# A change to a kernel

A Trainium2 kernel in Tile. Each change is traced through the code before it is run; then its result is given, and at the end why.

## The inputs

From the reference program:

~~~python
D_MODEL = 2048
BATCH = 1
SEQ = 256
DEPTH = 1
DEC_BATCH = 1
DEC_SEQ = 32
PAST_LEN = 256
CHUNK = 64
Q_BLOCK = 128
HEAD_DIM = 128
SELF_WIDTH = 1536
DIFF_HEADS = SELF_WIDTH // (2 * HEAD_DIM)
DIFF_VDIM = 2 * HEAD_DIM
SB_HEADS = SELF_WIDTH // HEAD_DIM
MEM_HEADS = 4
MEM_WIDTH = MEM_HEADS * HEAD_DIM
MIX_WIDTH = SELF_WIDTH + MEM_WIDTH
N_MEM = 256
IN_WIDTH = 3 * SELF_WIDTH + MEM_WIDTH
N_BUCKETS = 32
MAX_DISTANCE = 128
PEER_HEADS = 8
PEER_QDIM = 256
N_KEYS = 128
N_EXPERTS = N_KEYS * N_KEYS
PEER_TOPK = 16
PEER_BLOCK = 256
N_MIXERS = 2
N_DIFF = (DEPTH + 1) // 2
ALPHA = (2 * DEPTH) ** 0.25
BETA = (8 * DEPTH) ** -0.25
LN_EPS = 1e-5
kernel_name = "hybrid_diffattn_stickbreak_peer_stream_step"
_drawn_inputs = setup_inputs
def setup_inputs(seed: int = 0) -> dict:
    key = jax.random.key(seed)
    ks = jax.random.split(key, 20)
    def nrm(k, shape, scale):
        return jax.random.normal(k, shape, jnp.float32) * scale
    return {
        "x_prompt": nrm(ks[0], (BATCH, SEQ, D_MODEL), 1.0),
        "x_sample": nrm(ks[1], (DEC_BATCH, DEC_SEQ, D_MODEL), 1.0),
        "cache_self_k": nrm(ks[2], (DEPTH, DEC_BATCH, PAST_LEN, SELF_WIDTH), 1.0),
        "cache_self_v": nrm(ks[3], (DEPTH, DEC_BATCH, PAST_LEN, SELF_WIDTH), 1.0),
        "cache_mem_k": nrm(ks[4], (DEPTH, DEC_BATCH, N_MEM, MEM_HEADS, HEAD_DIM), 1.0),
        "cache_mem_v": nrm(ks[5], (DEPTH, DEC_BATCH, N_MEM, MEM_HEADS, HEAD_DIM), 1.0),
        "mem_prompt": nrm(ks[6], (BATCH, N_MEM, D_MODEL), 1.0),
        "w_in": nrm(ks[7], (DEPTH, D_MODEL, IN_WIDTH), D_MODEL ** -0.5),
        "w_o": nrm(ks[8], (DEPTH, MIX_WIDTH, D_MODEL), BETA * MIX_WIDTH ** -0.5),
        "w_mem_k": nrm(ks[9], (DEPTH, D_MODEL, MEM_WIDTH), D_MODEL ** -0.5),
        "w_mem_v": nrm(ks[10], (DEPTH, D_MODEL, MEM_WIDTH), D_MODEL ** -0.5),
        "rel_bias_table": nrm(ks[11], (N_BUCKETS, DIFF_HEADS), 0.5),
        "diff_lambda": nrm(ks[12], (N_DIFF, 4, HEAD_DIM), 0.1),
        "diff_subln_g": 1.0 + nrm(ks[13], (N_DIFF, DIFF_VDIM), 0.02),
        "ln_g": 1.0 + nrm(ks[14], (DEPTH, 2, D_MODEL), 0.02),
        "ln_b": nrm(ks[15], (DEPTH, 2, D_MODEL), 0.02),
        "peer_w_q": nrm(ks[16], (DEPTH, D_MODEL, PEER_HEADS * PEER_QDIM), D_MODEL ** -0.5),
        "peer_sub_keys": nrm(ks[17], (DEPTH, PEER_HEADS, 2, N_KEYS, PEER_QDIM // 2), (PEER_QDIM // 2) ** -0.5),
        "peer_u": nrm(ks[18], (DEPTH, N_EXPERTS, D_MODEL), D_MODEL ** -0.5),
        "peer_v": nrm(ks[19], (DEPTH, N_EXPERTS, D_MODEL), BETA * PEER_HEADS ** -0.5),
    }
def setup_inputs(seed=0):
    import zlib
    import numpy as np
    out = dict(_drawn_inputs(seed))
    spreads = {}
    factors = {'diff_subln_g': 5.358, 'cache_mem_k': 4.225, 'cache_mem_v': 3.358}
    for name, (base, spread) in spreads.items():
        noise = np.random.default_rng([zlib.crc32(name.encode()), seed]).standard_normal(out[name].shape)
        drawn = base * np.exp(spread * noise) if base else spread * noise
        out[name] = __import__('jax').numpy.asarray(drawn.astype(out[name].dtype))
    for name, factor in factors.items():
        out[name] = (out[name] * factor).astype(out[name].dtype)
    return out
~~~

## The kernel

This version passes the check below. Parts that the changes do not touch are left out, as marked.

~~~python
from collections import deque
from contextlib import ExitStack
import concourse.bass as bass
import concourse.tile as tile
from concourse import mybir
from concourse._compat import with_exitstack
from concourse.masks import make_identity
F32 = mybir.dt.float32
F32R = mybir.dt.float32r
I32 = mybir.dt.int32
U32 = mybir.dt.uint32
AF = mybir.ActivationFunctionType
OP = mybir.AluOpType
AX = mybir.AxisListType
P = 128
D = 2048
DT = 16
NTOK = 288
ND = 224
NPROMPT = 256
NNEW = 32
SW = 1536
HEADS = 6
MEMH = 4
ALPHA = 2.0 ** 0.25
EPS = 1e-5
SCALE = 128.0 ** -0.5
LAM_INIT = 0.8 - 0.6
NEG = -1.0e30
NREL = 416
K = 16
NKEY = 128
SPLIT = 96
AHEAD = 2
RAW = 4
G0 = 64
GFIRST = 40
VEND = 226
URATE = 0.38
@with_exitstack
def tile_stream_step(ctx: ExitStack, tc, xT_d, xn_d, memT_d, ckT_d, cv_d, cmkT_d, cmv_d,
                     win_d, wo_d, wmk_d, wmv_d, rel_d, hot_d, lam_d, sub_d, lncol_d, lnrow_d,
                     wq_d, keys_d, ut_d, u_d, v_d,
                     y_o, kT_o, v_o, mkT_o, mv_o, dbg=None, stop=None):
    nc = tc.nc
    dbg = dbg or {}
    def dump(name, src):
        if name in dbg:
            nc.gpsimd.dma_start(dbg[name], src)
    const = ctx.enter_context(tc.tile_pool(name="const", bufs=1))
    strm = ctx.enter_context(tc.tile_pool(name="strm", bufs=3))
    psA = ctx.enter_context(tc.tile_pool(name="psA", bufs=4, space=bass.MemoryType.PSUM))
    psB = ctx.enter_context(tc.tile_pool(name="psB", bufs=4, space=bass.MemoryType.PSUM))
    dram = ctx.enter_context(tc.tile_pool(name="dram", bufs=1, space=bass.MemoryType.DRAM))
    ctx.enter_context(tc.manual_schedule())
    bank = [0]
    def num():
        bank[0] += 1
        return bank[0]
    def pa():
        return psA.tile([P, 512], F32, tag="a", name=f"pa{num()}")
    def pb():
        return psB.tile([P, 512], F32, tag="b", name=f"pb{num()}")
    def split_to(hi, lo, raw):
        nc.scalar.copy(hi, raw)
        nc.vector.tensor_sub(lo, raw, hi.bitcast(F32))
    keep = ctx.enter_context(tc.tile_pool(name="keep", bufs=1))
    x1g = keep.tile([P, D], F32, tag="x1g", name="x1g")
    e1T = keep.tile([P, ND], F32, tag="e1T", name="e1T")
    e2T = keep.tile([P, ND], F32, tag="e2T", name="e2T")
    gT = keep.tile([P, ND], F32, tag="gT", name="gT")
    ne1T = keep.tile([P, ND], F32, tag="ne1T", name="ne1T")
    ngT = keep.tile([P, ND], F32, tag="ngT", name="ngT")
    gidx = keep.tile([P, 2, 64], I32, tag="gidx", name="gidx")
    ggate = keep.tile([P, 64], F32, tag="ggate", name="ggate")
    gact = keep.tile([P, 2, 64], F32, tag="gact", name="gact")
    x1T_s = dram.tile([DT, P, ND], F32, tag="x1Ts", name="x1Ts")
    oTs = ExitStack()
    oTp = oTs.enter_context(tc.tile_pool(name="oTp", bufs=1, side="right"))
    oTh = oTp.tile([P, DT, NTOK], F32R, tag="oTh", name="oTh")
    oTl = oTp.tile([P, DT, NTOK], F32R, tag="oTl", name="oTl")
    xs = ExitStack()
    xp = xs.enter_context(tc.tile_pool(name="xp", bufs=1))
    xh = xp.tile([P, DT, NTOK], F32R, tag="xh", name="xh")
    xl = xp.tile([P, DT, NTOK], F32R, tag="xl", name="xl")
    mkT = xp.tile([P, MEMH, NPROMPT], F32, tag="mkT", name="mkT")
    mv = xp.tile([P, 2, 512], F32, tag="mv", name="mv")
    ms = ExitStack()
    memp = ms.enter_context(tc.tile_pool(name="memp", bufs=1, side="right"))
    memh = memp.tile([P, DT, NPROMPT], F32R, tag="memh", name="memh")
    meml = memp.tile([P, DT, NPROMPT], F32R, tag="meml", name="meml")
    def flat(t, a, b):
        return t[:, a:b].rearrange("p a b -> p (a b)")
    def mem_chunk(c):
        a, b = 4 * c, 4 * c + 4
        return flat(memT_d, a, b), 1024, flat(memh, a, b), flat(meml, a, b)
    def x_chunk(c):
        a, b = 3 * c, min(3 * c + 3, DT)
        return flat(xT_d, a, b), (b - a) * NTOK, flat(xh, a, b), flat(xl, a, b)
    def weight(src):
        return src, 1024, None, None
    M = [mem_chunk(c) for c in range(4)]
    X = [x_chunk(c) for c in range(6)]
    MK = [weight(wmk_d[h, half]) for h in range(MEMH) for half in range(2)]
    MV = [weight(wmv_d[u]) for u in range(8)]
    plan = [M[0], MK[0], M[1], M[2], MK[1], M[3], MK[2], MK[3], X[0], MK[4], MK[5], X[1], MK[6], X[2], MK[7], X[3],
            MV[0], X[4], MV[1], X[5]] + MV[2:]
    A1_TILES = []
    for h in range(HEADS):
        A1_TILES += [("v", h, c, 24 + 2 * h + c) for c in range(2)]
        A1_TILES += [("q", h, c, 2 * h + c) for c in range(2)]
        A1_TILES += [("k", h, c, 12 + 2 * h + c) for c in range(2)]
        if 1 <= h <= MEMH:
            A1_TILES.append(("m", h - 1, 0, 35 + h))
    plan += [weight(win_d[t, half]) for *_, t in A1_TILES for half in range(2)]
    plan += [weight(wo_d[c, half]) for half in range(2) for c in range(4)]
    plan += [weight(wo_d[c, half]) for c in range(4, DT) for half in range(2)]
    Q_TILES = [2 * (pr + 4 * r) + c for pr in range(4) for r in range(2) for c in range(2)]
    plan += [weight(wq_d[t, half]) for half in range(2) for t in Q_TILES[:2]]
    plan += [weight(wq_d[t, half]) for t in Q_TILES[2:] for half in range(2)]
    plan += [weight(ut_d[i, half]) for i in range(NKEY) for half in range(2)]
    plan += [weight(v_d[i * P:(i + 1) * P, half * 1024:(half + 1) * 1024]) for half in range(2) for i in range(NKEY)]
    loaded, parts = {}, {}
    at = {"load": 0, "split": 0, "take": 0}
    def stream(n, ahead=AHEAD):
        while at["split"] <= min(n + ahead, len(plan) - 1):
            k = at["split"]
            while at["load"] <= min(k, len(plan) - 1):
                load_next()
            src, cols, hi, lo = plan[k]
            if hi is None:
                hi = strm.tile([P, 1024], F32R, tag="hi", name=f"hi{k}")
                lo = strm.tile([P, 1024], F32R, tag="lo", name=f"lo{k}")
                parts[k] = (hi, lo)
            split_to(hi, lo, loaded.pop(k)[:, :cols])
            at["split"] += 1
        while at["load"] <= min(n + RAW, len(plan) - 1):
            load_next()
    def load_next():
        k = at["load"]
        src, cols, _, _ = plan[k]
        raw = strm.tile([P, 1024], F32, tag="raw", name=f"raw{k}", bufs=RAW)
        nc.sync.dma_start(raw[:, :cols], src)
        loaded[k] = raw
        at["load"] += 1
    def take(ahead=AHEAD):
        while plan[at["take"]][2] is not None:
            at["take"] += 1
        n = at["take"]
        at["take"] += 1
        stream(n, ahead)
        return parts.pop(n)
    stages = []
    slow = deque()
    pace = {"rate": 0.0, "left": 0.0}
    def tick():
        for g in list(stages):
            try:
                next(g)
            except StopIteration:
                stages.remove(g)
        pace["left"] = min(pace["left"] + pace["rate"], 2.0 * pace["rate"])
        while pace["left"] > 0 and slow:
            try:
                pace["left"] -= next(slow[0])
            except StopIteration:
                slow.popleft()
    def drain(gen):
        for _ in gen:
            pass
    def mm_unit(ps, half, mh, ml, n, ticks=(3, 7)):
        hi, lo = take()
        for k in range(8):
            d = half * 8 + k
            wh, wl = hi[:, k * P:(k + 1) * P], lo[:, k * P:(k + 1) * P]
            nc.tensor.matmul(ps[:, :n], wh, mh[:, d, :n], start=(d == 0), stop=False)
            nc.tensor.matmul(ps[:, :n], wh, ml[:, d, :n], start=False, stop=False)
            nc.tensor.matmul(ps[:, :n], wl, mh[:, d, :n], start=False, stop=(d == DT - 1))
            if k in ticks:
                tick()
    def proj(mh, ml, n):
        ps = pa()
        for half in range(2):
            mm_unit(ps, half, mh, ml, n)
        return ps
    def rsqrt(pool, out, v, n, rows=P):
        t = pool.tile([P, 3, n], F32, tag=f"rs{n}", name=f"rs{num()}")[:rows]
        nc.scalar.activation(t[:, 1], v, AF.Sqrt, bias=eps[:rows])
        nc.vector.tensor_scalar(t[:, 0], v, EPS, None, op0=OP.add)
        nc.vector.reciprocal(t[:, 1], t[:, 1])
        nc.vector.tensor_mul(t[:, 2], t[:, 1], t[:, 1])
        nc.vector.tensor_mul(t[:, 2], t[:, 2], t[:, 0])
        nc.vector.tensor_scalar(t[:, 2], t[:, 2], -0.5, 1.5, op0=OP.mult, op1=OP.add)
        nc.vector.tensor_mul(out, t[:, 1], t[:, 2])
    stream(-1)
    eps = const.tile([P, 1], F32, tag="eps", name="eps")
    nc.vector.memset(eps, EPS)
    ident = const.tile([P, P], F32, tag="ident", name="ident")
    make_identity(nc, ident)
    identr = const.tile([P, P], F32R, tag="identr", name="identr")
    nc.vector.tensor_copy(identr, ident)
    iota = const.tile([P, NKEY], F32, tag="iota", name="iota")
    nc.gpsimd.iota(iota, pattern=[[1, NKEY]], base=0, channel_multiplier=0,
                   allow_small_or_imprecise_dtypes=True)
    lncol = const.tile([P, 2, DT], F32, tag="lncol", name="lncol")
    nc.gpsimd.dma_start(lncol, lncol_d)
    hot = memp.tile([32, NREL], F32, tag="hot", name="hot")
    nc.gpsimd.dma_start(hot, hot_d)
    rel = memp.tile([32, HEADS], F32, tag="rel", name="rel")
    nc.gpsimd.dma_start(rel, rel_d)
    relb = memp.tile([32, HEADS, P], F32, tag="relb", name="relb")
    bvec = memp.tile([P, HEADS, NREL], F32, tag="bvec", name="bvec")
    W = HEADS * NREL
    bias_s = dram.tile([P, W], F32, tag="bias", name="bias_s")
    def bias_job():
        nc.vector.tensor_copy(relb, rel.unsqueeze(2).to_broadcast([32, HEADS, P]))
        yield
        for h in range(HEADS):
            ps = pb()
            nc.tensor.matmul(ps[:, :NREL], relb[:, h], hot, start=True, stop=True)
            yield
            nc.scalar.copy(bvec[:, h], ps[:, :NREL])
        nc.gpsimd.dma_start(bias_s, bvec.rearrange("p a b -> p (a b)"))
    for h in range(MEMH):
        ps = proj(memh, meml, NPROMPT)
        nc.scalar.copy(mkT[:, h], ps[:, :NPROMPT])
        if h == 0:
            stages.append(bias_job())
    nc.gpsimd.dma_start(mkT_o.rearrange("(h p) t -> p h t", p=P), mkT)
    pv = [pa(), pa()]
    for u in range(8):
        hi, lo = take()
        for kk in range(2):
            d = 2 * u + kk
            wh, wl = hi[:, kk * 512:(kk + 1) * 512], lo[:, kk * 512:(kk + 1) * 512]
            for t in range(2):
                mh, ml = memh[:, d, t * P:(t + 1) * P], meml[:, d, t * P:(t + 1) * P]
                nc.tensor.matmul(pv[t], mh, wh, start=(d == 0), stop=False)
                nc.tensor.matmul(pv[t], mh, wl, start=False, stop=False)
                nc.tensor.matmul(pv[t], ml, wh, start=False, stop=(d == DT - 1))
        tick()
    for t in range(2):
        nc.scalar.copy(mv[:, t], pv[t])
    nc.gpsimd.dma_start(mv_o.rearrange("(t p) c -> p t c", p=P), mv)
    while stages:
        tick()
    ms.close()
    ats = ExitStack()
    att = ats.enter_context(tc.tile_pool(name="att", bufs=1, side="right"))
    wk = ats.enter_context(tc.tile_pool(name="wk", bufs=2, side="right"))
    b0 = att.tile([P, HEADS, P], F32, tag="b0", name="b0")
    b1 = att.tile([P, HEADS, 2 * P], F32, tag="b1", name="b1")
    bS = att.tile([NNEW, HEADS, NTOK], F32, tag="bS", name="bS")
    bs = bias_s[:]
    def diag(off, rows, n):
        return bass.AP(tensor=bs.tensor, offset=bs.offset + off, ap=[[W - 1, rows], [NREL, HEADS], [1, n]])
    nc.gpsimd.dma_start(b0, diag(288, P, P))
    nc.gpsimd.dma_start(b1, diag(160, P, 2 * P))
    nc.gpsimd.dma_start(bS, diag(32, NNEW, NTOK))
    lamv = att.tile([P, 4, P], F32, tag="lamv", name="lamv")
    nc.gpsimd.dma_start(lamv, lam_d.unsqueeze(0).to_broadcast([P, 4, P]))
    subg = att.tile([P, 2 * P], F32, tag="subg", name="subg")
    nc.gpsimd.dma_start(subg, sub_d.to_broadcast([P, 2 * P]))
    cmk = att.tile([P, MEMH, 256], F32, tag="cmk", name="cmk")
    nc.gpsimd.dma_start(cmk, cmkT_d)
    cmv = att.tile([P, 2, 512], F32, tag="cmv", name="cmv")
    nc.gpsimd.dma_start(cmv, cmv_d)
    lams = att.tile([P, 4], F32, tag="lams", name="lams")
    lamt = att.tile([P, P], F32, tag="lamt", name="lamt")
    neglam = lams[:, 3:4]
    def setup_job():
        for _ in range(14):
            yield
        nc.vector.memset(b0[0:64, :, 64:128], NEG)
        nc.vector.memset(b1[0:64, :, 192:256], NEG)
        yield
        for j in range(2):
            nc.vector.scalar_tensor_tensor(lamt, lamv[:, 2 * j], 1.0, lamv[:, 2 * j + 1], op0=OP.mult, op1=OP.mult,
                                           accum_out=lams[:, j:j + 1])
        yield
        nc.scalar.activation(lams[:, 0:2], lams[:, 0:2], AF.Exp)
        yield
        nc.vector.tensor_sub(lams[:, 2:3], lams[:, 1:2], lams[:, 0:1])
        nc.vector.tensor_scalar(neglam, lams[:, 2:3], -LAM_INIT, None, op0=OP.add)
    def out_T(ps, kt):
        split_to(oTh[:, kt], oTl[:, kt], ps[:, :NTOK])
    def diff_attend(h, qT, kT, vT, ck, cv):
        vn = wk.tile([P, 2, 256], F32, tag="vn", name=f"vn{h}", bufs=1)
        vs = wk.tile([NNEW, 256], F32, tag="vs", name=f"vs{h}", bufs=1)
        tv, ts = pb(), pb()
        for t in range(2):
            for c in range(2):
                nc.tensor.transpose(tv[:, (2 * t + c) * P:(2 * t + c + 1) * P], vT[:, c, t * P:(t + 1) * P], ident)
        for c in range(2):
            nc.tensor.transpose(ts[:NNEW, c * P:(c + 1) * P], vT[:, c, NPROMPT:NTOK], ident)
        yield
        nc.scalar.copy(vn.rearrange("p a b -> p (a b)"), tv)
        nc.scalar.copy(vs, ts[:NNEW, :256])
        nc.gpsimd.dma_start(v_o[0:NPROMPT, h * 256:(h + 1) * 256].rearrange("(t p) c -> p t c", p=P), vn)
        nc.gpsimd.dma_start(v_o[NPROMPT:NTOK, h * 256:(h + 1) * 256], vs)
        TT = ((0, P, P, b0), (P, P, 2 * P, b1), (NPROMPT, NNEW, NTOK, bS))
        L = [wk.tile([P, 2, nk], F32, tag=f"L{t}", name=f"L{h}_{t}", bufs=1)[:rows]
             for t, (_, rows, nk, _) in enumerate(TT)]
        st = [wk.tile([P, 12], F32, tag=f"st{t}", name=f"st{h}_{t}")[:rows] for t, (_, rows, _, _) in enumerate(TT)]
        pl = [pb(), pb()]
        for t in range(2):
            q0, rows, nk, _ = TT[t]
            for c in range(2):
                nc.tensor.matmul(pl[t][:, c * nk:(c + 1) * nk], qT[:, c, q0:q0 + rows], kT[:, c, 0:nk],
                                 start=True, stop=True)
        yield
        for t in range(2):
            nk, bt = TT[t][2:]
            nc.vector.scalar_tensor_tensor(L[t], pl[t][:, :2 * nk].rearrange("p (c k) -> p c k", c=2), SCALE,
                                           bt[:, h].unsqueeze(1).to_broadcast([P, 2, nk]), op0=OP.mult, op1=OP.add)
        ps = [pb(), pb()]
        for c in range(2):
            nc.tensor.matmul(ps[c][:NNEW, :256], qT[:, c, NPROMPT:NTOK], ck[:, c], start=True, stop=True)
            nc.tensor.matmul(ps[c][:NNEW, 256:NTOK], qT[:, c, NPROMPT:NTOK], kT[:, c, NPROMPT:NTOK],
                             start=True, stop=True)
        yield
        for c in range(2):
            nc.vector.scalar_tensor_tensor(L[2][:, c], ps[c][:NNEW, :NTOK], SCALE, bS[:, h], op0=OP.mult, op1=OP.add)
        for t in range(2):
            nc.vector.tensor_reduce(out=st[t][:, 0:2], in_=L[t], op=OP.max, axis=AX.X)
            nc.vector.tensor_scalar(st[t][:, 2:4], st[t][:, 0:2], -1.0, None, op0=OP.mult)
        yield
        nc.vector.tensor_reduce(out=st[2][:, 0:2], in_=L[2], op=OP.max, axis=AX.X)
        nc.vector.tensor_scalar(st[2][:, 2:4], st[2][:, 0:2], -1.0, None, op0=OP.mult)
        def expo(t):
            for c in range(2):
                nc.scalar.activation(L[t][:, c], L[t][:, c], AF.Exp, bias=st[t][:, 2 + c:3 + c],
                                     accum_out=st[t][:, 4 + c:5 + c])
        w = [wk.tile([P, nk], F32, tag=f"w{t}", name=f"w{h}_{t}", bufs=1)[:rows]
             for t, (_, rows, nk, _) in enumerate(TT)]
        def weights(t):
            rows = TT[t][1]
            nc.vector.reciprocal(st[t][:, 6:8], st[t][:, 4:6])
            nc.vector.scalar_tensor_tensor(st[t][:, 8:9], st[t][:, 7:8], neglam[:rows], st[t][:, 4:5],
                                           op0=OP.mult, op1=OP.mult)
            nc.vector.scalar_tensor_tensor(w[t], L[t][:, 1], st[t][:, 8:9], L[t][:, 0], op0=OP.mult, op1=OP.add)
        expo(0)
        expo(1)
        yield
        expo(2)
        weights(0)
        weights(1)
        yield
        weights(2)
        wT = [wk.tile([P, nb, rows], F32, tag=f"wT{t}", name=f"wT{h}_{t}", bufs=1)
              for t, (nb, rows) in enumerate(((1, P), (2, P), (3, NNEW)))]
        tp = [pb(), pb()]
        nc.tensor.transpose(tp[0][:, 0:P], w[0], ident)
        for b in range(2):
            nc.tensor.transpose(tp[0][:, (b + 1) * P:(b + 2) * P], w[1][:, b * P:(b + 1) * P], ident)
        yield
        nc.scalar.copy(wT[0][:, 0], tp[0][:, 0:P])
        nc.scalar.copy(wT[1].rearrange("p b q -> p (b q)"), tp[0][:, P:3 * P])
        for b in range(3):
            n = P if b < 2 else NNEW
            nc.tensor.transpose(tp[1][:n, b * NNEW:(b + 1) * NNEW], w[2][:, b * P:b * P + n], ident[:NNEW, :NNEW])
        yield
        nc.scalar.copy(wT[2][:, 0:2], tp[1][:, :2 * NNEW].rearrange("p (b q) -> p b q", b=2))
        nc.scalar.copy(wT[2][:NNEW, 2], tp[1][:NNEW, 2 * NNEW:3 * NNEW])
        po = [pb(), pb(), pb()]
        nc.tensor.matmul(po[0][:, :256], wT[0][:, 0], vn[:, 0], start=True, stop=True)
        for b in range(2):
            nc.tensor.matmul(po[1][:, :256], wT[1][:, b], vn[:, b], start=(b == 0), stop=(b == 1))
# ... lines 369 to 372 left out
        o = [wk.tile([P, 256], F32, tag=f"o{t}", name=f"o{h}_{t}", bufs=1)[:rows] for t, (_, rows, _, _) in enumerate(TT)]
        sq = wk.tile([P, 256], F32, tag="sq", name=f"sq{h}", bufs=1)
        ss = wk.tile([P, 2, 3], F32, tag="ss", name=f"ss{h}")
# ... lines 376 to 402 left out
    def mem_attend(h, mq):
        TT = ((0, P, mkT[:, h]), (P, P, mkT[:, h]), (NPROMPT, NNEW, cmk[:, h]))
# ... lines 405 to 408 left out
        st = [wk.tile([P, 4], F32, tag=f"ms{t}", name=f"ms{h}_{t}")[:rows] for t, (_, rows, _) in enumerate(TT)]
        p = [wk.tile([P, 256], F32, tag=f"o{t}", name=f"mp{h}_{t}", bufs=1)[:rows] for t, (_, rows, _) in enumerate(TT)]
# ... lines 411 to 429 left out
        pT = wk.tile([P, 2, NTOK], F32, tag="pT", name=f"pT{h}", bufs=1)
        nc.scalar.copy(pT[:, :, :NPROMPT], tp[0].rearrange("p (b q) -> p b q", b=2))
        nc.scalar.copy(pT[:, :, NPROMPT:], tp[1][:, :2 * NNEW].rearrange("p (b q) -> p b q", b=2))
        yield
        po = pb()
# ... lines 435 to 444 left out
    def attend_chain():
        while True:
            while attends:
                busy.append(1)
                yield from attends.popleft()
                busy.pop()
                yield
            yield
    chain = attend_chain()
    stages.append(chain)
    T = {}
    for nm, h, c, _ in A1_TILES:
        if nm == "v" and c == 0:
            T = {}
            ck = wk.tile([P, 2, 256], F32, tag="ck", name=f"ck{h}")
            nc.gpsimd.dma_start(ck, ckT_d[:, h])
            cv = wk.tile([P, 2, 256], F32, tag="cv", name=f"cv{h}")
            nc.gpsimd.dma_start(cv, cv_d[:, :, h * 256:(h + 1) * 256])
        ps = proj(xh, xl, NTOK)
        if nm == "m":
            mq = wk.tile([P, NTOK], F32, tag="mq", name=f"mq{h}")
            nc.scalar.copy(mq, ps[:, :NTOK])
            attends.append(mem_attend(h, mq))
            continue
        if c == 0:
            T[nm] = wk.tile([P, 2, NTOK], F32, tag=nm + "T", name=f"{nm}T{h}")
        nc.scalar.copy(T[nm][:, c], ps[:, :NTOK])
        if nm == "k" and c == 1:
            nc.gpsimd.dma_start(kT_o[h * 256:(h + 1) * 256].rearrange("(c p) t -> p c t", p=P), T[nm])
            attends.append(diff_attend(h, T["q"], T["k"], T["v"], ck, cv))
    pw = [pa() for _ in range(4)]
    for c in range(4):
        mm_unit(pw[c], 0, oTh, oTl, NTOK, ticks=(1, 3, 5, 7))
    while attends or busy:
        tick()
    stages.remove(chain)
# ... lines 481 to 487 left out
    x1p = x1s.enter_context(tc.tile_pool(name="x1p", bufs=1))
    x1h = x1p.tile([P, DT, NTOK], F32R, tag="x1h", name="x1h")
    x1l = x1p.tile([P, DT, NTOK], F32R, tag="x1l", name="x1l")
    qp = x1s.enter_context(tc.tile_pool(name="qp", bufs=2))
    keys = qp.tile([P, 16, NKEY], F32, tag="keys", name="keys", bufs=1)
    ns = ExitStack()
    nat = ns.enter_context(tc.tile_pool(name="nat", bufs=1))
    nwk = ns.enter_context(tc.tile_pool(name="nwk", bufs=3))
    xn = nat.tile([P, 3, D], F32, tag="xn", name="xn")
    grow = nat.tile([P, 2, D], F32, tag="grow", name="grow")
    def load_rows(c):
        cs = slice(c * 256, (c + 1) * 256)
        nc.gpsimd.dma_start(xn[:, :, cs], xn_d[:, :, cs])
    def load_norm(c):
        cs = slice(c * 512, (c + 1) * 512)
        nc.gpsimd.dma_start(grow[:, :, cs], lnrow_d[:, 0, cs].unsqueeze(0).to_broadcast([P, 2, 512]))
        nc.gpsimd.dma_start(keys[:, 4 * c:4 * c + 4], keys_d[:, 4 * c:4 * c + 4])
    for c in range(2):
        load_rows(c)
    stat = nat.tile([P, 3, DT, 6], F32, tag="stat", name="stat")
    mvr = nat.tile([P, 3, 4], F32, tag="mvr", name="mvr")
    def residual(c, ps):
        ot = nwk.tile([P, 3, P], F32, tag="ot", name=f"ot{c}", bufs=5)
        nc.scalar.copy(ot[:, 0:2].rearrange("p a b -> p (a b)"), ps[:, 0:256])
        nc.scalar.copy(ot[:, 2].rearrange("p (a b) -> p a b", a=2),
                       ps[:, ND:NTOK].unsqueeze(1).to_broadcast([P, 2, 64]))
        for _ in range(max(1, 8 - c)):
# ... lines 515 to 524 left out
    def start_residual(c, ps):
        g = residual(c, ps)
        next(g)
        stages.append(g)
    for c in range(4):
        mm_unit(pw[c], 1, oTh, oTl, NTOK)
# ... lines 531 to 533 left out
    for c in range(4, DT):
# ... lines 535 to 537 left out
        elif c < 12:
            load_norm(c - 8)
    while stages:
        tick()
    for t in range(3):
# ... lines 543 to 548 left out
    xcp = xcs.enter_context(tc.tile_pool(name="xcp", bufs=1, side="right"))
    ux = xcp.tile([P, DT, 2, ND], F32R, tag="ux", name="ux")
    tks = ExitStack()
    tk = tks.enter_context(tc.tile_pool(name="tk", bufs=1, side="right"))
    tw = tks.enter_context(tc.tile_pool(name="tw", bufs=1, side="right"))
    s_all = tk.tile([P, 20, 2, NKEY], F32, tag="sall", name="s_all")
    best = tk.tile([P, 3, 8, K], F32, tag="best", name="best")
    e1n = tk.tile([P, 3, 8, K], F32, tag="e1n", name="e1n")
    e2n = tk.tile([P, 3, 8, K], F32, tag="e2n", name="e2n")
    gn = best
    ROWS = (P, 96, P)
    def topk(units):
        V = nc.vector
        st = []
        for q, (t, h, u) in enumerate(units):
            R = ROWS[t]
            def new(tag, shape, dt=F32, share=None, q=q, R=R, t=t, h=h):
                return tw.tile([P] + shape, dt, tag=f"{share or tag}{q}", name=f"{tag}{t}_{h}")[:R]
            st.append(dict(R=R, s=s_all[:R, u], sv=new("sv", [2, K]), si=new("si", [2, K], U32), sf=new("sf", [2, K]),
                           s2=new("s2", [2, NKEY]), ca=new("ca", [K, K]), new=new, pos=new("pos", [K], U32),
                           ab=new("ab", [2, K], U32), abf=new("abf", [2, K]), bv=best[:R, t, h],
# ... lines 570 to 574 left out
        for x, c in both:
            V.max_index(out=x["si"][:, c, 0:8], in_max=x["sv"][:, c, 0:8], in_values=x["s"][:, c])
            if c == 0 and x is st[-1]:
                yield 0.64 * n
        yield 0.22 * n
# ... lines 580 to 588 left out
        for x in st:
            R = x["R"]
# ... lines 591 to 617 left out
        for c, key in ((0, "ca"), (1, "cb")):
            for x in st:
                R = x["R"]
# ... lines 621 to 632 left out
    def gates(t, nh):
        R = ROWS[t]
        g = gn[:R, t, :nh]
        bt = best[:R, t, :nh]
        sm = tw.tile([P, 2, 8], F32, tag="gsm", name=f"gsm{t}")[:R, :, :nh]
# ... lines 638 to 646 left out
    def dense_choice(t):
        yield from gates(t, 8)
        R = ROWS[t]
        for src, dst in ((e1n, e1T), (e2n, e2T), (gn, gT)):
            tp = pb()
            nc.tensor.transpose(tp[:, :R], src[:R, t].rearrange("p h k -> p (h k)"), ident[:R, :R])
            yield 0.8
            nc.scalar.copy(dst[:, t * P:t * P + R], tp[:, :R])
            yield 0.8
        ts = slice(t * P, t * P + R)
# ... lines 657 to 660 left out
    def gathered_choice():
        yield from gates(2, 4)
        nc.vector.tensor_copy(ggate, gn[:, 2, 0:4].rearrange("p h k -> p (h k)"))
        ef = tw.tile([P, 2, 64], F32, tag="ca0", name="ef")
# ... lines 665 to 673 left out
    def rows_job():
        for a in range(2):
            cs = slice(a * 1024, (a + 1) * 1024)
            nc.vector.tensor_mul(x1g[:, cs], xn[:, 2, cs], grow[:, 0, cs])
            yield 1.15
            nc.vector.tensor_add(x1g[:, cs], x1g[:, cs], grow[:, 1, cs])
            yield 1.15
        ns.close()
        dump("x1g", x1g)
    def copy_job():
        for d4 in range(4):
            ds = slice(4 * d4, 4 * d4 + 4)
            nc.scalar.copy(ux[:, ds, 0], x1h[:, ds, :ND].bitcast(F32))
            yield
            nc.scalar.copy(ux[:, ds, 1], x1l[:, ds, :ND].bitcast(F32))
            yield
    def normed_rows(c2):
        cw = slice(c2 * 256, (c2 + 1) * 256)
        for t in range(2):
            nc.scalar.activation(xn[:, t, cw], xn[:, t, cw], AF.Identity, bias=mvr[:, t, 3:4], scale=mvr[:, t, 2:3])
        nc.vector.tensor_scalar(xn[:, 2, cw], xn[:, 2, cw], mvr[:, 2, 2:3], mvr[:, 2, 3:4], op0=OP.mult, op1=OP.add)
    def normed_turn(c):
        tp = pb()
        cs = slice(c * P, (c + 1) * P)
        nc.tensor.transpose(tp[:, 0:P], xn[:, 0, cs], ident)
        nc.tensor.transpose(tp[:, P:2 * P], xn[:, 1, cs], ident)
        nc.tensor.transpose(tp[:, 2 * P:NTOK], xn[32:64, 2, cs], ident[32:64, 32:64])
        return tp
    def normed_hi(c, tp):
        xr = nwk.tile([P, NTOK], F32, tag="xr", name=f"xr{c}", bufs=6)
        nc.vector.tensor_scalar(xr, tp[:, :NTOK], lncol[:, 0, c:c + 1], lncol[:, 1, c:c + 1], op0=OP.mult, op1=OP.add)
        nc.scalar.copy(x1h[:, c], xr)
        nc.gpsimd.dma_start(x1T_s[c], xr[:, :ND])
        return xr
    def normed_lo(c, xr):
        nc.vector.tensor_sub(x1l[:, c], xr, x1h[:, c].bitcast(F32))
    def scores(qT, h, r, c, sp, s2):
# ... lines 711 to 716 left out
        if c == 1:
            nc.scalar.copy(s_all[:, h].rearrange("p a b -> p (a b)"), sp[:, :256])
            nc.scalar.copy(s_all[:96, 8 + h].rearrange("p a b -> p (a b)"), sp[:96, 256:])
            if r == 1:
                pr = h - 4
                nc.scalar.copy(s_all[:, 16 + pr].rearrange("p a b -> p (a b)"), s2[:, :256])
                if pr % 2:
                    at1 = min(1, len(slow))
                    slow.insert(at1, topk([(2, pr - 1, 15 + pr), (2, pr, 16 + pr)]))
                    if pr == 3:
                        slow.insert(at1 + 1, gathered_choice())
                slow.append(topk([(0, pr, pr), (0, h, h)]))
    tiles = [(pr, r, c) for pr in range(4) for r in range(2) for c in range(2)]
    banks = {}
    def done(q, ps):
        pr, r, c = tiles[q]
        h = pr + 4 * r
        if r == 0 and c == 0:
            banks["s2"] = pb()
        if c == 0:
            banks["sp"] = pb()
        qT = qp.tile([P, NTOK], F32, tag="qT", name=f"qT{q}")
        nc.scalar.copy(qT, ps[:, :NTOK])
        stages.append(scores(qT, h, r, c, banks["sp"], banks["s2"]))
    pq = [pa(), pa()]
    normed_rows(0)
    normed_rows(1)
    turned = {c: normed_turn(c) for c in range(3)}
    raws = {c: normed_hi(c, turned.pop(c)) for c in range(2)}
    normed_lo(0, raws.pop(0))
    for half in range(2):
        units = [take(AHEAD - q) for q in range(2)] if half == 0 else [take(0)]
        if half == 0:
            turns = [(k, q) for k in range(8) for q in range(2)]
        else:
            turns = [(0, 0), (1, 0), (0, 1), (1, 1)] + [(k, q) for k in range(2, 8) for q in range(2)]
        seen = set()
        for k, q in turns:
            d = half * 8 + k
            if k not in seen:
                seen.add(k)
                if d % 2 == 0 and d // 2 + 2 < 8:
                    normed_rows(d // 2 + 2)
                if d + 3 < DT:
                    turned[d + 3] = normed_turn(d + 3)
                if d + 2 < DT:
                    raws[d + 2] = normed_hi(d + 2, turned.pop(d + 2))
                if d + 1 < DT:
                    normed_lo(d + 1, raws.pop(d + 1))
            if q == len(units):
                units.append(take(0))
            if half == 1 and k == 4 and q == 0:
                stream(at["take"] - 1, 1)
            hi, lo = units[q]
            wh, wl = hi[:, k * P:(k + 1) * P], lo[:, k * P:(k + 1) * P]
            nc.tensor.matmul(pq[q][:, :NTOK], wh, x1h[:, d], start=(d == 0), stop=False)
            nc.tensor.matmul(pq[q][:, :NTOK], wh, x1l[:, d], start=False, stop=False)
            nc.tensor.matmul(pq[q][:, :NTOK], wl, x1h[:, d], start=False, stop=(d == DT - 1))
    dump("x1h", x1h.bitcast(F32))
    slow.append(rows_job())
    stages.append(copy_job())
    pace["rate"] = 0.85
    for q in range(2):
        done(q, pq[q])
    for q in range(2, 16):
        done(q, proj(x1h, x1l, NTOK))
    while stages:
        tick()
    if "s_all" in dbg:
# ... lines 786 to 788 left out
    x1s.close()
    slow.append(dense_choice(0))
    for h in range(0, 8, 2):
        slow.append(topk([(1, h, 8 + h), (1, h + 1, 9 + h)]))
    slow.append(dense_choice(1))
    gat = ctx.enter_context(tc.tile_pool(name="gat", bufs=3))
    tmpp = ctx.enter_context(tc.tile_pool(name="tmpp", bufs=2))
    bigs = ExitStack()
    bigA = bigs.enter_context(tc.tile_pool(name="bigA", bufs=1)).tile([P, SPLIT, ND], F32, tag="bigA", name="bigA")
    big = [(0, SPLIT, bigA)]
    def hrow(i):
        return bigA[:, i] if i < SPLIT else big[1][2][:, i - SPLIT]
    u_rows = u_d.rearrange("e (a d) -> (e a) d", a=2)
    v_rows = v_d.rearrange("e (a d) -> (e a) d", a=2)
    class Rows:
        def __init__(self, table, name, use):
            self.table, self.name, self.use = table, name, use
            self.tiles, self.used = {}, 0
        def fetch(self, g):
            s, a = divmod(g, 2)
            if g < 128:
                t = gat.tile([P, 1024], F32, tag="rows", name=f"{self.name}{s}_{a}")
                nc.gpsimd.indirect_dma_start(out=t, out_offset=None, in_=self.table,
                                             in_offset=bass.IndirectOffsetOnAxis(ap=gidx[:, a, s:s + 1], axis=0))
                self.tiles[g] = t
        def upto(self, n):
            while self.used < min(n, 128):
                g = self.used
                if g == 0:
                    for k in range(3):
                        self.fetch(k)
                self.use(*divmod(g, 2), self.tiles.pop(g))
                self.fetch(g + 3)
                self.used += 1
    def use_u(s, a, rows):
        nc.vector.scalar_tensor_tensor(rows, rows, 1.0, x1g[:, a * 1024:(a + 1) * 1024], op0=OP.mult, op1=OP.mult,
                                       accum_out=gact[:, a, s:s + 1])
    def one_hots(t0):
        Bt = big[2].tile([P, 2, NKEY], F32, tag="ohB", name=f"ohB{t0}")
        At = big[2].tile([P, 2, NKEY], F32, tag="ohA", name=f"ohA{t0}")
        nc.vector.tensor_tensor(out=Bt, in0=iota.unsqueeze(1).to_broadcast([P, 2, NKEY]),
                                in1=e2T[:, t0:t0 + 2].unsqueeze(2).to_broadcast([P, 2, NKEY]), op=OP.is_equal)
        for j in range(2):
            t = t0 + j
            nc.scalar.activation(At[:, j], iota, AF.Abs, bias=ne1T[:, t:t + 1])
            nc.scalar.activation(At[:, j], At[:, j], AF.Relu, bias=gT[:, t:t + 1], scale=ngT[:, t:t + 1])
        return Bt, At
    def gate_in(t0, ps, done):
        pg = ps.rearrange("p (t i) -> p i t", t=4)
        for i0, n, bt in big[:2]:
            a = min(max(done - i0, 0), n)
            if a > 0:
                sl = bt[:, 0:a, t0:t0 + 4]
                nc.vector.tensor_tensor(out=sl, in0=sl, in1=pg[:, i0:i0 + a], op=OP.mult)
            if a < n:
                nc.vector.tensor_copy(bt[:, a:n, t0:t0 + 4], pg[:, i0 + a:i0 + n])
    def finish_act(i, ps, gated):
        small = tmpp.tile([P, ND], F32R, tag="small", name=f"small{i}")
        nc.scalar.copy(small, ps[:, ND:2 * ND])
        yield
        nc.tensor.matmul(ps[:, :ND], identr, small, start=False, stop=True, skip_group_check=True)
# ... lines 850 to 852 left out
        else:
            tmp = tmpp.tile([P, ND], F32, tag="tmp", name=f"tmp{i}")
# ... lines 855 to 859 left out
    def gate_jobs():
        hots, banks = {}, {}
        n2 = ND // 2
        for j in range(n2 + 4):
# ... lines 864 to 866 left out
            if 0 <= m < n2:
                if m % 2 == 0:
                    banks[m // 2] = pb()
                Bt, At = hots.pop(m)
                for k in range(2):
                    c = (2 * (m % 2) + k) * P
                    nc.tensor.matmul(banks[m // 2][:, c:c + P], Bt[:, k], At[:, k], start=True, stop=True)
            g = j - 3
            if g >= 0 and g % 2 == 0 and g // 2 in banks:
                yield g // 2, banks.pop(g // 2)
            else:
                yield None
    gates_it = None
# ... lines 880 to 883 left out
    for i in range(NKEY):
        ps = pa()
        for half in range(2):
            n = 2 * i + half
            hi, lo = take()
            for k in range(8):
                d = half * 8 + k
                wh, wl = hi[:, k * P:(k + 1) * P], lo[:, k * P:(k + 1) * P]
                nc.tensor.matmul(ps[:, :2 * ND], wh, ux[:, d].rearrange("p a t -> p (a t)"), start=(d == 0), stop=False,
                                 skip_group_check=True)
# ... lines 894 to 896 left out
            if i == G0 - 1 and half == 0:
                if dbg is not None and "trace" in dbg:
                    print("left", len(slow), "from", g_from)
                while slow:
                    drain(slow.popleft())
                tks.close()
                bigB = bigs.enter_context(tc.tile_pool(name="bigB", bufs=1)).tile([P, NKEY - SPLIT, ND], F32, tag="bigB",
                                                                                 name="bigB")
                big.append((SPLIT, NKEY - SPLIT, bigB))
                ohs = ExitStack()
                big.append(ohs.enter_context(tc.tile_pool(name="ohp", bufs=2, side="right")))
# ... lines 908 to 914 left out
            if "gathered" in flags:
# ... lines 916 to 918 left out
                if i < G0:
                    ug.upto(GFIRST * (n + 1 - g_from) // (2 * G0 - g_from))
                else:
                    ug.upto(GFIRST + (128 - GFIRST) * (n + 1 - 2 * G0) // (2 * (NKEY - G0) - 4))
        g = finish_act(i, ps, gated)
        next(g)
        stages.append(g)
    assert ug.used == 128 and gated == ND
    while stages:
        tick()
    ohs.close()
    xcs.close()
    dump("big", bigA)
    vw = ctx.enter_context(tc.tile_pool(name="vw", bufs=2, side="right"))
    yT = ctx.enter_context(tc.tile_pool(name="yp", bufs=1, side="right")).tile([P, DT, ND], F32, tag="yT", name="yT")
    batches = {}
    def batch(b, pieces=1):
        if b < 64:
            i = 4 * (b % 32)
            bt, o = (bigA, i) if i < SPLIT else (bigB, i - SPLIT)
            hs = vw.tile([P, 4, 2, ND], F32R, tag="hs", name=f"hs{b}")
            w = 4 // pieces
            for q in range(pieces):
                split_to(hs[:, q * w:(q + 1) * w, 0], hs[:, q * w:(q + 1) * w, 1], bt[:, o + q * w:o + (q + 1) * w])
            batches[b] = hs
    batch(0, 4)
    vacc = x1g
    def gathered_h():
# ... lines 947 to 958 left out
        yield 0.1
    slow.append(gathered_h())
    for d4 in range(4):
        nc.gpsimd.dma_start(yT[:, 4 * d4:4 * d4 + 4], x1T_s[4 * d4:4 * d4 + 4].rearrange("a p b -> p a b"))
    def use_v(s, a, rows):
        va = vacc[:, a * 1024:(a + 1) * 1024]
        nc.vector.scalar_tensor_tensor(va, rows, ggate[:, s:s + 1], va, op0=OP.mult, op1=OP.add)
    def evac(half, dt, acc):
        d = half * 8 + dt
        small = tmpp.tile([P, ND], F32R, tag="small", name=f"vsm{d}")
        nc.scalar.copy(small, acc[:, ND:2 * ND])
        yield
        nc.tensor.matmul(acc[:, :ND], identr, small, start=False, stop=True, skip_group_check=True)
        nc.vector.scalar_tensor_tensor(yT[:, d], yT[:, d], ALPHA, acc[:, :ND], op0=OP.mult, op1=OP.add)
    def stats(pool, rows, n):
        st = pool.tile([P, n, 6], F32, tag="nst", name=f"nst{num()}", bufs=2)[:rows]
        mr = pool.tile([P, 4], F32, tag="nmr", name=f"nmr{num()}", bufs=2)[:rows]
        return st, mr
    def scale_shift(pool, st, mr, rows):
        nc.vector.bn_aggr(mr[:, 0:2], st.rearrange("p a b -> p (a b)"))
        rsqrt(pool, mr[:, 2:3], mr[:, 1:2], 1, rows)
        nc.vector.scalar_tensor_tensor(mr[:, 3:4], mr[:, 0:1], -1.0, mr[:, 2:3], op0=OP.mult, op1=OP.mult)
    def ln_row(t, which, rows, c):
        nc.gpsimd.dma_start(t, lnrow_d[which:which + 1, 1, c * 1024:(c + 1) * 1024].to_broadcast([rows, 1024]))
    last = {}
    def finish_gathered():
        up = [gat.tile([P, 1024], F32, tag="rows", name=f"up{c}") for c in range(2)]
# ... lines 986 to 993 left out
        gb = [gat.tile([P, 1024], F32, tag="rows", name=f"gb{j}") for j in range(2)]
# ... lines 995 to 1002 left out
        for c in range(2):
# ... lines 1004 to 1011 left out
            if c == 0:
                gb = [gat.tile([P, 1024], F32, tag="rows", name=f"gb{2 + j}") for j in range(2)]
# ... lines 1014 to 1016 left out
        for c in range(2):
            ln_row(vacc[:, c * 1024:(c + 1) * 1024], 0, P, c)
            t = gat.tile([P, 1024], F32, tag="rows", name=f"bb{c}")
# ... lines 1020 to 1027 left out
    def turn(g, t):
        R = rows2[t]
        nat2[g, t] = tp = pa() if t == 0 else pb()
        for m in range(4):
            nc.tensor.transpose(tp[:R, m * P:(m + 1) * P], yT[:, 4 * g + m, t * P:t * P + R], ident)
    def quarter_stats(g, t):
        nc.vector.bn_stats(vs[t][0][:, g], nat2[g, t][:rows2[t]])
    for half in range(2):
        tail = 2 + half
        groups = [[i] for i in range(NKEY - tail)] + [list(range(NKEY - tail, NKEY))]
        for group in groups:
            last_group = len(group) > 1
            units = []
            for q, i in enumerate(group):
                units.append(take(AHEAD - q))
                if i % 4 == 1:
                    batch((half * NKEY + i) // 4 + 1)
            if last_group and half == 1:
                while slow:
                    drain(slow.popleft())
            if group[0] == 0:
                accs = [None] * 8
            for dt in range(8):
                if group[0] == 0:
                    if half and dt == 2:
                        drain(evs)
                    accs[dt] = pa() if dt < 4 else pb()
                for (hi, lo), i in zip(units, group):
                    hs = batches[(half * NKEY + i) // 4]
                    wh, wl = hi[:, dt * P:(dt + 1) * P], lo[:, dt * P:(dt + 1) * P]
                    nc.tensor.matmul(accs[dt][:, :2 * ND], wh, hs[:, i % 4].rearrange("p a t -> p (a t)"),
                                     start=(i == 0), stop=False, skip_group_check=True)
                    nc.tensor.matmul(accs[dt][:, :ND], wl, hs[:, i % 4, 0], start=False, stop=False,
                                     skip_group_check=True)
                if last_group:
# ... lines 1063 to 1066 left out
                    evs = g
                    if half == 1 and dt in (5, 6):
                        turn(dt - 5, 0)
                        quarter_stats(dt - 5, 0)
            if last_group and half == 1:
                drain(evs)
            n = half * NKEY + group[-1]
            if n % 4 == 3:
                del batches[n // 4]
            tick()
            if "vacc" in flags and vg.used < 128:
                if v_from is None:
                    v_from = n
                vg.upto(128 * (n + 1 - v_from) // (VEND - v_from))
                if vg.used == 128:
                    slow.append(finish_gathered())
    bigs.close()
    fin = ctx.enter_context(tc.tile_pool(name="fin", bufs=1))
# ... lines 1085 to 1089 left out
    def shifted(t):
        for g in range(4):
            outs[t, g] = fin.tile([P, 512], F32, tag=f"o{t}_{g}", name=f"fo{t}_{g}")[:rows2[t]]
            nc.scalar.activation(outs[t, g], nat2[g, t][:rows2[t]], AF.Identity, bias=vs[t][1][:, 3:4],
                                 scale=vs[t][1][:, 2:3])
    def finished(t):
        R = rows2[t]
        for g in range(4):
            cs = slice(g * 512, (g + 1) * 512)
            o = outs[t, g]
            nc.vector.tensor_mul(o, o, vacc[:R, cs])
            b = last[g // 2][:R, (g % 2) * 512:(g % 2 + 1) * 512]
            (nc.vector if g % 2 else nc.gpsimd).tensor_tensor(out=o, in0=o, in1=b, op=OP.add)
            nc.sync.dma_start(y_o[t * P:t * P + R, cs], o)
    scale_shift(fin, vs[0][0], vs[0][1], rows2[0])
# ... lines 1105 to 1111 left out
def _bucket_hot():
    import numpy as np
    rel = np.arange(NREL) - 288
    n = np.abs(rel)
    big = 8 + sum((n >= t).astype(np.int64) for t in (12, 16, 23, 32, 46, 64, 91))
    b = np.where(rel > 0, 16, 0) + np.where(n < 8, n, big)
    return (np.arange(32)[:, None] == b[None, :]).astype(np.float32)
def _layout(i):
    import numpy as np
    def c(a):
        return np.ascontiguousarray(a)
    def wtile(w):
        return c(w.reshape(2, 8, P, w.shape[1] // P, P).transpose(3, 0, 2, 1, 4).reshape(-1, 2, P, 1024))
# ... lines 1125 to 1151 left out
_OUTS = [("y", (NTOK, D)), ("kT", (SW, NTOK)), ("vn", (NTOK, SW)), ("mkT", (512, 256)), ("mvn", (256, 512))]
def kernel(**inputs):
# ... lines 1154 to 1158 left out
    args = [nc.dram_tensor("in_" + n, a.shape, mybir.dt.from_np(a.dtype), kind="ExternalInput").ap()
            for n, a in arrays.items()]
    args += [nc.dram_tensor("out_" + n, s, F32, kind="ExternalOutput").ap() for n, s in _OUTS]
# ... lines 1162 to 1170 left out
~~~

## The check

Each version is built for the chip and then run in the instruction-level simulator with its race detector on. The run must end, and the outputs must be finite and agree with the reference within bounds. A version can fail by a data race, a semaphore race, a deadlock, NaN or inf, wrong values, a read of memory that it has not written, or a refusal by the build. The simulator fills memory that was never written with NaN and refuses most reads of bytes that still belong to an earlier tile. Tile gives a tile its slot at its first write; tiles of one tag take their slots in the order in which the code first writes them, while other ready work may be reordered; a deadlock over slots is found when the kernel is built.

## Change 1, to the kernel above

~~~diff
--- before.py
+++ after.py
@@ -120,7 +120,7 @@
     plan += [weight(wq_d[t, half]) for t in Q_TILES[2:] for half in range(2)]
     plan += [weight(ut_d[i, half]) for i in range(NKEY) for half in range(2)]
     plan += [weight(v_d[i * P:(i + 1) * P, half * 1024:(half + 1) * 1024]) for half in range(2) for i in range(NKEY)]
-    loaded, parts = {}, {}
+    loaded, parts, pending = {}, {}, []
     at = {"load": 0, "split": 0, "take": 0}
     def stream(n, ahead=AHEAD):
         while at["split"] <= min(n + ahead, len(plan) - 1):
@@ -132,10 +132,18 @@
                 hi = strm.tile([P, 1024], F32R, tag="hi", name=f"hi{k}")
                 lo = strm.tile([P, 1024], F32R, tag="lo", name=f"lo{k}")
                 parts[k] = (hi, lo)
-            split_to(hi, lo, loaded.pop(k)[:, :cols])
+                raw = loaded.pop(k)
+                nc.scalar.copy(hi, raw)
+                pending.append((k, hi, lo, raw))
+            else:
+                split_to(hi, lo, loaded.pop(k)[:, :cols])
             at["split"] += 1
         while at["load"] <= min(n + RAW, len(plan) - 1):
             load_next()
+    def settle():
+        while pending:
+            _, hi, lo, raw = pending.pop(0)
+            nc.vector.tensor_sub(lo, raw, hi.bitcast(F32))
     def load_next():
         k = at["load"]
         src, cols, _, _ = plan[k]
@@ -148,7 +156,10 @@
             at["take"] += 1
         n = at["take"]
         at["take"] += 1
+        settle()
         stream(n, ahead)
+        if pending and pending[0][0] <= n:
+            settle()
         return parts.pop(n)
     stages = []
     slow = deque()
@@ -165,6 +176,7 @@
                 pace["left"] -= next(slow[0])
             except StopIteration:
                 slow.popleft()
+        settle()
     def drain(gen):
         for _ in gen:
             pass
~~~

### Trace

**Step 1. The hunks.**
- Hunk 1: adds the Python list `pending`. No instruction.
- Hunk 2a, in `stream`: for weight entries (`hi is None`) only `nc.scalar.copy(hi, raw)` is emitted, and `(k, hi, lo, raw)` is queued. Chunk entries keep `split_to`. Tags `hi`, `lo` (3 slots each, pool `strm`), `raw` (`bufs=RAW`, 4 slots).
- Hunk 2b: new `settle()` emits `nc.vector.tensor_sub(lo, raw, hi.bitcast(F32))` for each queued entry, oldest first.
- Hunk 3, in `take`: `settle()` before `stream`, and again after it if `pending[0][0] <= n`.
- Hunk 4: `settle()` at the end of `tick`.

No PSUM bank, explicit semaphore, shape or pool size changes.

**Step 2. Operands.** Weight entries have `cols` = 1024, so `raw` equals `raw[:, :cols]`, and the load fills all of it. The copy is SBUF fp32 to SBUF F32R on ScalarE. The subtraction is on VectorE with two SBUF inputs, both starting at partition 0, so the different-quadrant hang described in the Trainium skill, "VectorE: DVE Perf Modes", does not apply. Shapes are [128, 1024] throughout.

**Step 3. Is `lo` of unit n written before its matmuls are traced?** Every consumer gets the pair from `take`. The first `settle()` there empties the queue. `stream` then appends ascending k, so an entry with k ≤ n sits at the head, and `if pending and pending[0][0] <= n: settle()` flushes it before `return parts.pop(n)`. The `take(0)` calls, which split unit n itself, fall under this line. At the end of the plan the last entry is settled in its own `take` or an earlier one, so nothing stays queued.

**Step 4. The raw ring, start of the plan.** Question: can a load need the slot of a raw tile whose subtraction is traced later? Raw k+4 takes a slot that an earlier raw tile has freed. Weights sit at indices 1, 4, 6, 7, 9, 10, 12, 14, 16, 18, then 20 onward.
- `stream(-1)`: splits 0 and 1, pending [1], loads up to 3.
- `take` n=1: settles 1, splits chunks 2 and 3, loads up to 5. Slots come from raw 0 and 1, both fully read.
- n=4: splits 4 (pending), 5, 6 (pending), then `while at["load"] <= min(n + RAW, ...)` loads up to 8. Load 8 needs a slot, and the subtraction of raw 4 is traced after it, by the post-`stream` `settle()` since 4 ≤ 4.

The trace order is inverted here. Raw 8 is a separate tile, released and allocated by Tile, so no bytes are shared unordered. The remaining question is a cycle. Load 8 is on the sync queue and waits for a slot. Sub 4 is on VectorE and needs load 4, copy hi 4, and a `lo` slot (second use of the tag, free). Ahead of it on VectorE is the subtraction of chunk 5, which needs load 5, ahead of load 8 on sync. Nothing that sub 4 depends on lies behind load 8, so no cycle forms.

**Step 5. The other early trips.**
- n=6: queue already empty; splits 7 (pending) and 8; loads 9 and 10 use slots of raw tiles already subtracted.
- n=7: settles 7, splits 9, load 11 takes the slot of a raw tile already subtracted.
- n=9: splits 10 and 11; loads 12 and 13 take slots of raw tiles already subtracted; 9 was settled earlier.
- n=10: settles 10, splits 12, load 14 takes the slot of a raw tile already subtracted.
- n=12, 14, 16, 18: each splits n+1 and n+2, and loads up to n+4, whose slot is raw n, settled at the top of `take` at the latest.

One reordering needs a look. Chunk sub 8 is now traced before sub 7, and chunk sub 11 before sub 10. Chunk sub 8 needs load 8, whose slot is freed by a subtraction traced earlier. Chunk sub 11 needs load 11, whose slot is also freed by a subtraction traced earlier. Neither waits on the subtraction it overtook.

**Step 6. Steady state.** At `take` n=100: settle 101 if still queued, copy hi 102, load 104 into raw 100's slot. Sub 100 was traced at least a trip earlier. `lo` 102 is first written at the next `tick` or `take`, and it needs the slot of `lo` 99, whose matmuls were all traced before `take` 100. `hi` allocation is where it was. `lo` tiles are first written in ascending k through `pending.pop(0)`.

**Step 7. The query section, with several units held.** Let a be the first `wq` unit.
- `take(2)`: n=a, splits a+2 (pending), loads up to a+4.
- `take(1)`: n=a+1, settles a+2, loads a+5 (slot of raw a+1).
- Half 1, `take(0)`: n=a+2, no split, load a+6.
- At turn (0,1), `take(0)`: n=a+3, splits a+3 (pending), then load a+7 needs raw a+3's slot, and the settle follows.

This is the inversion of step 4 again. Sub a+3 needs load a+3, copy hi a+3 and the slot of `lo` a, whose half-0 matmuls precede. VectorE work ahead of it is `normed_rows`, `normed_hi` and `normed_lo`, which depend on transposes and ScalarE copies, and not on load a+7. No cycle.

**Step 8. The direct call `stream(at["take"] - 1, 1)`.** At k=4 it splits a+4 and leaves it pending. This loop has no `tick`, so sub a+4 is traced at the first `take` of `proj`, n=a+4, by the opening `settle()`, ahead of its matmuls. The call loads nothing new, since a+7 is already loaded. The following `take` splits a+5 and a+6 and loads a+8 into raw a+4's slot after that settle. `hi` a+5 and a+6 reuse the slots of a+2 and a+3, whose matmuls are traced by then.

**Step 9. The tail groups of the value phase.** Half 0, units m and m+1: `take(2)` splits m+2, and `take(1)` settles it into the slot of `lo` m−1, already consumed. The next `take`, n=m+2, splits m+3 and m+4 and loads m+6 into raw m+2's slot, settled. In half 1 the three last units are all split by the first tail `take`, and `stream` is capped by `len(plan) - 1`.

**Step 10. New neighbours on VectorE.** The subtraction now follows the VectorE work that `stages` and `slow` emit in a `tick`. Could that work wait on a matmul that needs this `lo`? Those matmuls are traced after the `take` that settles it. Stage work reads results of instructions traced before it. Where PSUM slots of `pa` and `pb` are released by stage readers, these only move earlier relative to the subtraction. The delayed release of a raw slot holds up only the sync queue's loads, checked in steps 4 to 9. No wait was removed, and Tile orders copy hi before the subtraction as a read after write.

**Step 11. Unprinted lines.** The bodies of `residual`, `scores`, `topk`, `finish_act` and the other partly omitted functions are not printed, so their VectorE work is judged only by where `tick` runs it.

**Step 12. Forecast.** The arithmetic is unchanged, every `lo` is written before its first read, and slot demand does not rise. The riskiest points are load 8 and load a+7, traced before the subtractions of raw 4 and raw a+3. Each is closed by `if pending and pending[0][0] <= n: settle()`, which emits a VectorE instruction that depends on nothing behind the load. A build-time deadlock there is the possible fault, but the printed lines show no cycle. The version is expected to pass.

Verdict before the run: it passes the check (chance of passing: 82 in 100).

### Result

The version passed the check.

## Why change 1 passed

A near version read memory that it had not written, or went out of bounds:

~~~text
RuntimeError: Attempt to read data for sbuf tensor lo4_169 (id: 41) accessed memory that's uninitialized
~~~

From that version to this one:

~~~diff
--- before.py
+++ after.py
@@ -135,5 +135,5 @@
                 raw = loaded.pop(k)
                 nc.scalar.copy(hi, raw)
-                pending.append((hi, lo, raw))
+                pending.append((k, hi, lo, raw))
             else:
                 split_to(hi, lo, loaded.pop(k)[:, :cols])
@@ -143,5 +143,5 @@
     def settle():
         while pending:
-            hi, lo, raw = pending.pop(0)
+            _, hi, lo, raw = pending.pop(0)
             nc.vector.tensor_sub(lo, raw, hi.bitcast(F32))
     def load_next():
@@ -159,4 +159,6 @@
         settle()
         stream(n, ahead)
+        if pending and pending[0][0] <= n:
+            settle()
         return parts.pop(n)
     stages = []
~~~

The change defers `nc.vector.tensor_sub(lo, raw, hi.bitcast(F32))` for weight units. The rule comes from the code and the message: `lo` of unit n must be written before `take` returns it, because `mm_unit` at once traces matmuls on `lo[:, k * P:(k + 1) * P]`.

The opening `settle()` covers only units split by an earlier call. Chunk entries in `plan` make `take` skip indices. `stream(-1)` splits 0 and 1, the take of n=1 splits chunks 2 and 3, and the next take has n=4 and splits 4, 5 and 6 itself. In the near version entry 4 stayed queued until the first `tick`, at k=3 of `mm_unit`. The matmul on `wl` at k=0 therefore read `lo4` before its write, which matches the message: `lo4_169`, uninitialized.

The lines `if pending and pending[0][0] <= n: settle()` close this. Entries are queued in ascending k, so the head is the smallest, and it is flushed before `return parts.pop(n)`. Storing `k` in the tuple makes that test possible. The `take(0)` for unit a+3 in the query section relies on the same lines; its failure without them is not run. The simulator pass settles nothing about the chip.

The trace in hindsight. Step 3 decided it, and step 4 ran the n=4 trip that the near version failed on. At least two statements are false. Step 3 says "The `take(0)` calls, which split unit n itself": only the second does (n=a+3). The first has n=a+2, already split by the earlier `take(2)`, as step 7 counts correctly. Step 5 says that the takes of n=7 and n=10 settle entries 7 and 10: both were already flushed by the `settle()` in `tick`, at k=3 of the `mm_unit` of units 6 and 9, which does not change the outcome. Step 12 rated the post-`stream` settle mainly as a guard against a slot deadlock at load 8 and load a+7; the near run shows its tested role is the unwritten `lo4`. The pass settles that neither inverted load deadlocks the build. Steps 9 and 10 rested partly on left-out lines of the value loop and the stage functions.

To carry over. When a tile's write is deferred through a queue in a look-ahead stream, run the take counter by hand over skipped indices and zero look-ahead calls. Check that a unit produced inside the call that returns it is flushed before its first reader is traced.
